# A change to a kernel

A Trainium2 kernel in raw Bass. Each change is traced through the code before it is run; then its result is given, and at the end why.

## The inputs

From the reference program:

~~~python
D_MODEL = 1024
BATCH = 1
SEQ = 512
DEPTH = 1
DEC_BATCH = 8
DEC_SEQ = 4
PAST_LEN = 256
PAGE_SIZE = 128
HEAD_DIM = 64
NSA_HEADS = D_MODEL // 128
NSA_KV_HEADS = 2
DSA_HEADS = D_MODEL // 128
DSA_KV_HEADS = 2
N_NSA_KV = 6
CMP_BLOCK = 32
CMP_STRIDE = 16
CMP_HIDDEN = 2 * HEAD_DIM
SEL_BLOCK = 64
N_SEL = 16
WINDOW = 512
IDX_HEADS = 4
IDX_DIM = 64
DSA_TOPK_MAX = 256
ROPE_THETA = 10000.0
Q_BLOCK = 128
EPS = 1e-6
NEG = -1e30
FORCED_SCORE = 1e4
IN_WIDTHS = (
    NSA_HEADS * HEAD_DIM,
    N_NSA_KV * NSA_KV_HEADS * HEAD_DIM,
    NSA_HEADS * 3,
    NSA_HEADS * HEAD_DIM,
    DSA_HEADS * HEAD_DIM,
    2 * DSA_KV_HEADS * HEAD_DIM,
    IDX_HEADS * IDX_DIM,
    IDX_DIM,
    IDX_HEADS,
    DSA_HEADS * HEAD_DIM,
    2 * D_MODEL,
)
IN_TOTAL = sum(IN_WIDTHS)
kernel_name = 'nsa_dsa_gated_hybrid_step'
_drawn_inputs = setup_inputs
def setup_inputs(seed: int = 0) -> dict:
    key = jax.random.key(seed)
    ks = jax.random.split(key, 20)
    f32 = jnp.float32
    n_pages = PAST_LEN // PAGE_SIZE
    n_used = DEC_BATCH * n_pages
    n_pool = n_used + (n_used + 3) // 4
    wb = min(WINDOW, PAST_LEN)
    width = NSA_HEADS * HEAD_DIM
    def nrm(k, shape, s=1.0):
        return jax.random.normal(k, shape, f32) * s
    page_table = jax.random.permutation(ks[0], n_pool)[:n_used].reshape(DEC_BATCH, n_pages).astype(jnp.int32)
    return {
        'x_prompt': nrm(ks[1], (BATCH, SEQ, D_MODEL)),
        'x_sample': nrm(ks[2], (DEC_BATCH, DEC_SEQ, D_MODEL)),
        'cache_nsa_kv': nrm(ks[3], (DEPTH, n_pool, PAGE_SIZE, 4, NSA_KV_HEADS, HEAD_DIM)),
        'cache_dsa_kv': nrm(ks[4], (DEPTH, n_pool, PAGE_SIZE, 2, DSA_KV_HEADS, HEAD_DIM)),
        'cache_dsa_idx_k': nrm(ks[5], (DEPTH, n_pool, PAGE_SIZE, IDX_DIM)),
        'state_nsa_win_kv': nrm(ks[6], (DEPTH, DEC_BATCH, wb, 2, NSA_KV_HEADS, HEAD_DIM)),
        'page_table': page_table,
        'c_prompt': nrm(ks[7], (BATCH, D_MODEL)),
        'c_sample': nrm(ks[8], (DEC_BATCH, D_MODEL)),
        'norm_g': 1.0 + nrm(ks[9], (DEPTH, D_MODEL), 0.02),
        'w_ada': nrm(ks[10], (DEPTH, D_MODEL, 3 * D_MODEL), 0.5 * D_MODEL ** -0.5),
        'b_ada': nrm(ks[11], (DEPTH, 3 * D_MODEL), 0.01),
        'w_in': nrm(ks[12], (DEPTH, D_MODEL, IN_TOTAL), D_MODEL ** -0.5),
        'cmp_pe': nrm(ks[13], (DEPTH, 2, CMP_BLOCK, HEAD_DIM), 0.1),
        'cmp_w1': nrm(ks[14], (DEPTH, 2, CMP_BLOCK * HEAD_DIM, CMP_HIDDEN), (CMP_BLOCK * HEAD_DIM) ** -0.5),
        'cmp_w2': nrm(ks[15], (DEPTH, 2, CMP_HIDDEN, HEAD_DIM), CMP_HIDDEN ** -0.5),
        'w_up_nsa': nrm(ks[16], (DEPTH, width, D_MODEL), width ** -0.5),
        'w_up_dsa': nrm(ks[17], (DEPTH, DSA_HEADS * HEAD_DIM, D_MODEL), (DSA_HEADS * HEAD_DIM) ** -0.5),
        'w_out': nrm(ks[18], (DEPTH, D_MODEL, D_MODEL), D_MODEL ** -0.5),
        'final_g': 1.0 + nrm(ks[19], (D_MODEL,), 0.02),
    }
def setup_inputs(seed=0):
    import zlib
    import numpy as np
    out = dict(_drawn_inputs(seed))
    spreads = {}
    factors = {'cache_nsa_kv': 4.409,
     'cache_dsa_kv': 2.688,
     'cache_dsa_idx_k': 3.016,
     'norm_g': 2.921,
     'b_ada': 4.218,
     'cmp_pe': 8.0,
     'cmp_w1': 3.86,
     'cmp_w2': 3.099,
     'final_g': 2.84}
    for name, (base, spread) in spreads.items():
        noise = np.random.default_rng([zlib.crc32(name.encode()), seed]).standard_normal(out[name].shape)
        drawn = base * np.exp(spread * noise) if base else spread * noise
        out[name] = jnp.asarray(drawn.astype(out[name].dtype))
    for name, factor in factors.items():
        out[name] = (out[name] * factor).astype(out[name].dtype)
    return out
~~~

## The kernel

This version passes the check below. Parts that the changes do not touch are left out, as marked.

~~~python
import math
from contextlib import ExitStack
import concourse.bass as bass
from concourse import mybir
F32 = mybir.dt.float32
F32R = mybir.dt.float32r
I32 = mybir.dt.int32
ALU = mybir.AluOpType
ACT = mybir.ActivationFunctionType
AX = mybir.AxisListType
P = 128
D = 1024
KT = D // P
SEQ = 512
NSEQ, NEW = 8, 4
NS = NSEQ * NEW
TOK = SEQ + NS
# ... lines 18 to 20 left out
NT = 5
HD = 64
# ... lines 23 to 31 left out
EPS = 1e-6
# ... lines 33 to 40 left out
STG = [0, 1, 0, 1, 2, 0]
BY_QUARTERS = (J_IDX, J_NQ, J_DQ)
ACT_READS = [1, 1, 1, 0, 1, 1]
CMP, SLC, WIN, DSA = range(4)
PLAIN, ROT, DSAQ = range(3)
G_JOBS = [("z", 0), ("z", 1)] + [(k, c) for c in range(2) for k in ("mn", "un", "md", "ud")] + [("y", 0), ("y", 1)]
JOBS = [("T", i) for i in range(6)] + G_JOBS
G_EVAC = {"z": "a", "mn": "a", "md": "a", "un": "v", "ud": "v", "y": "v"}
PIECES = [2 if k in ("un", "ud") else 4 for k, _ in JOBS]
FIRST = [sum(PIECES[:i]) for i in range(len(JOBS) + 1)]
def _plan_aux():
    aux = []
    def add(at, kind, n, e):
# ... lines 54 to 57 left out
    for kind, n, e in (("mod", (4, 0), "a"), ("qi", 0, "a"), ("modT", (4, 0), "v"), ("qi", 1, "v"), ("ki", 0, "a"),
                       ("si", 0, "v")):
        add(1, kind, n, e)
    for kind, n, e in (("cmpT", 0, "v"), ("cmpT", 1, "a"), ("k", SLC, "a"), ("kn", SLC, "v"), ("ikT", 0, "a"),
                       ("ikT", 1, "v"), ("ikT", 2, "a"), ("ikT", 3, "v")):
# ... lines 63 to 75 left out
    for kind, n, e in (("qs", ROT, "v"), ("hid", 0, "a"), ("mod", (4, 1), "a"), ("ck", 0, "v"), ("modT", (4, 1), "v")):
# ... lines 77 to 81 left out
    for kind, n, e in (("qs", DSAQ, "v"), ("hid", 1, "a"), ("mod", (5, 0), "a"), ("cvp", 0, "v"), ("cvs", 0, "a"),
                       ("cvs", 1, "v"), ("modT", (5, 0), "v")):
        add(4, kind, n, e)
    for kind, n, e in (("mod", (5, 1), "a"), ("selx", 0, "a"), ("selx", 1, "a"), ("modT", (5, 1), "v"),
                       ("grow", 0, "v"), ("grow", 1, "v"), ("k", WIN, "a"), ("kn", WIN, "v")):
# ... lines 87 to 109 left out
    kind, b = u[0], u[1]
# ... lines 111 to 123 left out
LOADS = []
# ... lines 125 to 129 left out
    for job, extra in ((1, [("ada", 4, 0)]), (2, []),
                       (3, [("cmpw", 0, 0), ("ada", 4, 1)]),
                       (4, [("cmpw", 1, 0), ("ada", 5, 0)]), (5, [("ada", 5, 1)])):
# ... lines 133 to 136 left out
    for job in range(7, len(JOBS)):
        weights(job)
_plan_loads()
TILES = (4, 0, 1, 2, 3)
SAMPLED = [i for i, x in enumerate(JOBS) if x[0] in "Ty"]
SAMPLES_AT = {0: (2, 2), SAMPLED[-2]: (1, 3)}
SLOTS = 2
FIRST_SLOTS, N_FIRST = 4, 8
# ... lines 145 to 150 stand in the diff
LOAD_AT = {key: i for i, key in enumerate(LOADS)}
N_DMAS = {"w": 1, "ada": 1, "cmpw": 1, "kv": 8}
def dmas_of(key):
    if key[0] == "w" and JOBS[key[1]][0] in ("un", "ud", "z"):
        return 2
    if key[0] == "kv" and key[1] == WIN:
# ... lines 157 to 160 left out
    at = 0
# ... lines 162 to 169 left out
def tables():
# ... lines 171 to 189 left out
    s4, g, j, tt = p // 32, p % 32 // 16, p % 16 // 4, p % 4
# ... lines 191 to 216 left out
def build(nc, a, o):
    ctx = ExitStack()
    with ctx:
        def sb(name, shape, dt=F32, st=ctx):
            return st.enter_context(nc.sbuf_tensor(name, shape, dt))
        def sem(name):
            return ctx.enter_context(nc.semaphore(name))
        tab = sb("tab", [P, NTAB])
        def tb(name, rows=P):
            return tab[0:rows, TAB[name][0]:TAB[name][1]]
        ident = tb("ident")
        hT = [sb(f"hT_{n}", [P, KT, TOK], F32R) for n in ("hi", "lo")]
        stage = [sb(f"stage{i}", [P, 2048]) for i in range(SLOTS)]
        whl = [[sb(f"w_{n}{i}", [P, 2, 512], F32R) for i in range(2)] for n in ("hi", "lo")]
# ... lines 231 to 239 left out
        norm = sb("norm_stats", [P, 32])
# ... lines 241 to 273 left out
        c_only = ExitStack()
        oT = sb("oT", [P, 8, TOK], F32, c_only)
# ... lines 276 to 278 left out
        prob = sb("prob", [P, 4, 2, SEQ], F32, c_only)
        oS = sb("o_sample", [P, 2, P], F32, c_only)
# ... lines 281 to 287 stand in the diff
        sg2 = sb("sig_d", [P, 4, TOK], F32, d)
        mt = sb("merged", [P, 4, TOK], F32, d)
        yb = sb("y", [P, NT, D], F32, d)
        fgb = sb("final_g", [P, D], F32, d)
        gateP = sb("gate_prompt", [P, D], F32, d)
        xs = stg[:, :, :].rearrange("p a n -> p (a n)")[:, 0:NT * D].rearrange("p (t n) -> p t n", t=NT)
# ... lines 294 to 296 left out
        ring = stage + [qT[q][:, :, :].rearrange("p j n -> p (j n)") for q in (PLAIN, ROT)]
# ... lines 298 to 303 left out
        gateS = sg2[:, :, :].rearrange("p a n -> p (a n)")[:, 0:2 * P]
# ... lines 305 to 307 left out
        bank = [psum[:, i, :] for i in range(8)]
        in_tab, in_tab2, in_c, in_small, in_w2, in_cached = sem("in_tab"), sem("in_tab2"), sem("in_c"), sem("in_small"), sem("in_w2"), sem("in_cached")
        in_x = [sem(f"in_x{t}") for t in range(NT)]
        in_pages = sem("in_pages")
        loaded = [sem(f"loaded{i}") for i in range(FIRST_SLOTS)]
        pe_freed = sem("pe_freed")
        hi_made, lo_made = sem("hi_made"), sem("lo_made")
        piece_used = sem("piece_used")
        act_step, dve_step, pool_step = sem("act_step"), sem("dve_step"), sem("pool_step")
        zeroed = sem("zeroed")
        csilu, c_turned, cT_made = sem("csilu"), sem("c_turned"), sem("cT_made")
        small_made = sem("small_made")
        mod_done, mod_copied = sem("mod_done"), sem("mod_copied")
        ab_done, ab_made = sem("ab_done"), sem("ab_made")
        squared, ms_made, rooted, xn_made = sem("squared"), sem("ms_made"), sem("rooted"), sem("xn_made")
        x_turned, h_made, h_hi, h_lo = sem("x_turned"), sem("h_made"), sem("h_hi"), sem("h_lo")
        t_done, t_dve, t_act, q_done = sem("t_done"), sem("t_dve"), sem("t_act"), sem("q_done")
        roped = sem("roped")
        aux_done, aux_act, aux_dve = sem("aux_done"), sem("aux_act"), sem("aux_dve")
        score_added = sem("score_added")
        sdots_weighted, sel_made = sem("sdots_weighted"), sem("sel_made")
        stored = {n: sem(f"stored_{n}") for n in ("idx", "kv", "dkv", "win", "old", "y")}
        s_done, masked, exped = sem("scores_done"), sem("masked"), sem("exped")
        r_made, scaled = sem("r_made"), sem("scaled")
        pt_done, pt_copied = sem("pt_done"), sem("pt_copied")
        pv_done, o_copied = sem("pv_done"), sem("o_copied")
        oS_laid, oS_turned = sem("oS_laid"), sem("oS_turned")
        g_done, g_act, g_dve = sem("g_done"), sem("g_act"), sem("g_dve")
        z_mul, oz_hi, oz_lo = sem("z_mul"), sem("oz_hi"), sem("oz_lo")
# ... lines 337 to 347 stand in the diff
        def sample_parts(job, w):
            if JOBS[job][0] == "y" or job == J_KV:
# ... lines 350 to 357 left out
        def rows(t):
            return NS if t == 4 else P
        def act_tiles(job, t):
            return 5 * sum(ACT_READS[:job]) + (place(t) + 1 if ACT_READS[job] else 0)
        def place(t):
            return TILES.index(t)
        def aux_wait(eng, kind, n):
            i = AUX_AT[(kind, n)]
            e = AUX[i][3]
            eng.wait_ge(aux_act if e == "a" else aux_dve, sum(x[3] == e for x in AUX[:i + 1]))
# ... lines 368 to 371 left out
        G0 = 6
        POOL_SPLITS = FIRST[G0]
        GA, GV = [0], [0]
        for kind, _ in G_JOBS:
            tiles = NT if kind == "y" else 4
            GA.append(GA[-1] + tiles * (G_EVAC[kind] == "a"))
            GV.append(GV[-1] + tiles * (G_EVAC[kind] == "v"))
        def g_read(eng, g, t):
            if G_EVAC[G_JOBS[g][0]] == "a":
                eng.wait_ge(g_act, GA[g] + t + 1)
            else:
                eng.wait_ge(g_dve, GV[g] + t + 1)
        def g_signals(g):
# ... lines 385 to 391 stand in the diff
                else:
                    eng.wait_ge(g_done, g_signals(g) + t // 2 + 1)
            elif t == 4:
                eng.wait_ge(q_done, 2 * SAMPLED.index(job) + 2)
            elif t == 3:
                eng.wait_ge(piece_used, FIRST[job + 1])
            elif g < 0:
                eng.wait_ge(t_done, 3 * job + t + 1)
            else:
                eng.wait_ge(g_done, g_signals(g) + t + 1)
# ... lines 402 to 405 left out
        def product(job, t):
            b = 4 * (job - G0) + t
            return psum[:, 2 * (b % 4):2 * (b % 4) + 2, 0:TOK // 2]
        def piece(n):
            job = max(j for j in range(len(JOBS)) if FIRST[j] <= n)
            q = n - FIRST[job]
# ... lines 412 to 417 stand in the diff
            kind = JOBS[key[1]][0]
            dst, hi = w_part(which, n, w), w_part(0, n, w)
            if kind == "T" or kind == "y":
                return [(dst, staged(key)[:, 2 * w * half:2 * w * half + 2 * w], hi)]
            m = {"z": 64, "un": 256, "ud": 256}.get(kind, P)
            src = staged(key)[:, :].rearrange("p (k n) -> p k n", n=2 * m)[:, :, half * m:half * m + m]
            return [(dst.rearrange("p (k n) -> p k n", n=m), src, hi.rearrange("p (k n) -> p k n", n=m))]
        def blocks_of(job):
            return 2 if JOBS[job][0] in ("un", "ud") else 1
        def h_part(x, k):
            return x[:, k, 0:SEQ] if k < KT else x[:, :, SEQ:TOK]
        def h_flat(i, k):
            return rope_b[:, i % 2, :] if k < KT else hS[:, :, :]
        def by_group(x):
            return x.rearrange("p (g j d) -> p g j d", g=2, j=4)
# ... lines 433 to 441 stand in the diff
            if kind == "ki":
                copy(kzi[0:64, 0, :], src[0:64, :])
# ... lines 444 to 481 left out
        def _(sp):
# ... lines 483 to 487 left out
            sp.dma_start(bada[:, :], a["b_ada"].rearrange("l (c n) -> (l c) n", c=6)).then_inc(in_small, 16)
            sp.dma_start(pages[:, :], a["page_table"].rearrange("s n -> (s n)").rearrange("(a n) -> a n", a=1)).then_inc(in_pages, 16)
# ... lines 490 to 492 left out
            def cached_rows(step):
                if step == 0:
                    sp.wait_ge(in_pages, 16)
                else:
                    sp.wait_ge(aux_done, AUX_AT[("ikT", 3) if step == 1 else ("raw", (0, 3))] + 1)
                for n in range(16):
# ... lines 499 to 502 left out
                    else:
                        v = cached[:, :].rearrange("p (s r c) -> p s r c", s=NSEQ, r=2)
                        h = n % NPAGE
                        sp.dma_start(v[64 * h:64 * h + 64, n // NPAGE, :, :],
                                     a["cache_nsa_kv"][0, pg, :, step - 1]
                                     .rearrange("a (q r) g d -> (a q) r (g d)", r=2)).then_inc(in_cached, 16)
            for i, key in enumerate(LOADS):
                kind, x, e = key
# ... lines 511 to 517 stand in the diff
                        if old[1] in SAMPLED:
                            sp.wait_ge(q_done, 2 * SAMPLED.index(old[1]) + old[2] + 1)
                    elif old[0] == "kv":
                        sp.wait_ge(pv_done, ORD[UNITS.index(("S", *old[1:]))] + 1)
                    elif old[0] == "cmpw":
                        sp.wait_ge(aux_done, AUX_AT[("hid", old[1])] + 1)
                    elif old[1] >= 4:
                        sp.wait_ge(aux_done, AUX_AT[("mod", old[1:])] + 1)
                    elif old[2]:
                        sp.wait_ge(mod_done, old[1] + 1)
# ... lines 528 to 534 stand in the diff
                        w = a["w_up_nsa" if job == "un" else "w_up_dsa"][0]
                        for g in range(2):
                            sp.dma_start(st[64 * g:64 * g + 64, :].rearrange("p (j n) -> p j n", j=4),
# ... lines 538 to 548 left out
                    if job == "z":
                        v = st[:, :].rearrange("p (k g n) -> p k g n", k=KT, g=2)
                        for g in range(2):
                            lo = at + 256 * g + P * e
# ... lines 553 to 569 left out
                else:
                    v = st[:, :].rearrange("p (n c) -> p n c", n=8)
                    if x == WIN:
                        sp.dma_start(v, a["state_nsa_win_kv"][0, 4 * e:4 * e + 4]
                                     .rearrange("s (h p) x g d -> p (s h) (x g d)", p=PAGE)).then_inc(loaded[s], 16)
                        continue
                    for n in range(8):
# ... lines 577 to 582 stand in the diff
            pool.memset(rT[:, :, R_PE[0]:R_PE[0] + 16], 0.0)
            pool.memset(rT[:, :, R_PE[1]:R_ALL], 0.0).then_inc(zeroed, 1)
            pool.memset(kzi[:, :, :], 0.0)
# ... lines 586 to 588 left out
            def stores(name, buf, n, m, prompt, sample):
                pool.dma_start(prompt, stg[:, buf, :].rearrange("p (t n) -> p t n", t=NT)[:, 0:4, n[0]:n[1]])\
                    .then_inc(stored[name], 16)
                pool.dma_start(sample, stg[0:NS, buf, 4 * 512 + m[0]:4 * 512 + m[1]]).then_inc(stored[name], 16)
            def split_lo(n):
                pool.wait_ge(hi_made, n + 1)
                arrived(pool, piece(n)[0])
                if n >= 2:
                    pool.wait_ge(piece_used, n - 1)
                for dst, src, hi in split_views(n, 1):
                    last = pool.tensor_tensor(dst, src, hi.bitcast(F32), ALU.subtract)
                last.then_inc(lo_made, 1)
            split_lo(0)
            split_lo(1)
            for job in range(6):
# ... lines 604 to 611 left out
                for t in TILES:
                    r = rows(t)
                    n = NT * job + place(t)
                    dst = stg[0:r, STG[job], 512 * t + c0:512 * t + c0 + HD * H]
                    rb = rope_b[0:r, n % 2, 0:HD * H]
                    if t == 4 and job in BY_QUARTERS:
                        dst, rb = stg_quarters(STG[job]), rope_b[:, n % 2, 0:P]
# ... lines 619 to 639 left out
            for u, unit in enumerate(UNITS):
# ... lines 641 to 645 left out
                if kind == "P":
                    n = NCP if b == CMP else P * (t + 1)
                    for g in range(2):
                        at = 3 * (4 * g + j) + b
                        pool.tensor_scalar(prob[:, u % 4, g, 0:n], prob[:, u % 4, g, 0:n], s[:, 6 + g:7 + g],
                                           1.0 if b == DSA else gates[:, t, at:at + 1], ALU.mult, ALU.mult)\
                            .then_inc(scaled, 1)
                else:
                    n = NCS if b == CMP else NKS
# ... lines 655 to 665 stand in the diff
        @block.tensor
        def _(pe):
            mm = pe.matmul
            def three(out, left, right, first, last, **kw):
                mm(out, left[0], right[0], start=first, stop=False, skip_group_check=True)
                mm(out, left[1], right[0], start=False, stop=False, skip_group_check=True)
                return mm(out, left[0], right[1], start=False, stop=last, skip_group_check=True)
# ... lines 673 to 722 left out
            def samples(job, e):
                left = hS
                if JOBS[job] == ("y", 0):
                    left = mS
                    pe.wait_ge(mT_lo, 4 * e + 4)
                    if not e:
                        g_read(pe, job - G0 - 1, 2)
                        g_read(pe, job - G0 - 2, 2)
                elif JOBS[job] == ("y", 1):
                    left = mS
                    if not e:
                        g_read(pe, job - G0 - 1, place(4))
                elif job and not e:
                    pe.wait_ge(t_dve, NT * (job - 1) + place(4) + 1)
                elif not job and not e:
                    pe.wait_ge(h_made, H_ORDER.index(4) + 1)
                _, _, w = piece(FIRST[job])
                arrived(pe, ("w", job, e))
                for k in range(4 * e, 4 * e + 4):
                    right = staged(("w", job, e))[:, w * (k % 4):w * (k % 4) + w]
                    for q, at, cols in sample_parts(job, right):
                        n = math.prod(cols.shape[1:])
                        out = bank[4][NS * q:NS * q + NS, at:at + n]
                        last = mm(out if len(cols.shape) == 2 else out.rearrange("p (g d) -> p g d", g=2),
                                  left[:, k, :], cols, start=(k == 0 and at == 0), stop=(k == KT - 1), skip_group_check=True)
                last.then_inc(q_done, 1)
            def token_major(job, left):
                for n in range(FIRST[job], FIRST[job + 1]):
                    pe.wait_ge(lo_made, n + 1)
# ... lines 752 to 758 left out
                    for e in range(2):
                        if q == SAMPLES_AT.get(job, (0, 2))[e]:
                            samples(job, e)
                    for t in range(4):
                        if q == 0 and 0 < job < G0:
                            pe.wait_ge(t_dve, NT * (job - 1) + place(t) + 1)
                        if q == 0 and job == 0:
                            pe.wait_ge(h_made, H_ORDER.index(t) + 1)
# ... lines 767 to 774 stand in the diff
                                         [w_part(x, n, w)[:, i * w:i * w + w] for x in range(2)],
                                         q == 0 and i == 0, final and i == 1)
                        if final and t < 3:
                            last.then_inc(t_done if job < G0 else g_done, 1)
                    last.then_inc(piece_used, 1)
                    if q == 0 and job == 0:
                        pe.wait_ge(h_made, H_ORDER.index(KT) + 1)
# ... lines 782 to 789 stand in the diff
                    g_read(pe, len(G_JOBS) - 4, 3)
                    pe.wait_ge(gate_spread, 1)
                    for k in range(KT):
                        mm(bank[5 + k // 4][:, P * (k % 4):P * (k % 4) + P], gate_p[:, k, :], ident, start=True, stop=True)
                else:
                    pe.wait_ge(gate_made, 1)
                for k in range(4):
                    last = mm(bank[7][NS * k:NS * k + NS, P * q:P * q + P], cT[:, 4 * q + k, :], ident, start=True,
                              stop=True)
                last.then_inc(gate_done, 1)
            def feature_major(job):
# ... lines 801 to 804 left out
                for n in range(FIRST[job], FIRST[job + 1]):
                    pe.wait_ge(lo_made, n + 1)
                    if n == FIRST[job] and kind in ("un", "ud"):
                        pe.wait_ge(oz_lo, 4 if kind == "un" else 8)
                    left = [w_part(x, n, 512).rearrange("p (k n) -> p k n", k=tiles) for x in range(2)]
# ... lines 810 to 834 left out
            def aux(slot):
                for i, (at, kind, n, _) in enumerate(AUX):
# ... lines 837 to 889 left out
                    elif kind in ("q", "qs"):
                        which, j = n if kind == "q" else (n, 0)
# ... lines 892 to 967 left out
            def scores(u):
# ... lines 969 to 981 left out
                elif kind == "P":
                    j, t = unit[2:]
                    left = qT[PLAIN if b == CMP else ROT if b < DSA else DSAQ][:, j, P * t:P * t + P]
# ... lines 985 to 989 left out
                elif kind == "K":
                    key = ("kv", b, unit[2])
# ... lines 992 to 997 left out
                else:
                    T = unit[2]
# ... lines 1000 to 1033 left out
            def values(u):
# ... lines 1035 to 1059 left out
                else:
                    T = unit[2]
# ... lines 1062 to 1069 left out
            def turn_samples(u):
                for w, n in LAST_OF.items():
                    if n == u and OWNERS[w][0] in "ND":
                        T = OWNERS[w][1]
# ... lines 1074 to 1077 left out
            for i in range(len(UNITS) + LAG + 3):
# ... lines 1079 to 1081 left out
                    turn(i - LAG)
                if 0 <= i - LAG - 1 < len(UNITS):
                    values(i - LAG - 1)
# ... lines 1085 to 1091 stand in the diff
        @block.scalar
        def _(act):
            A = act.activation
            told = {}
            latest = []
            def tell(s):
                told[id(s)] = told.get(id(s), 0) + 1
                latest[:] = [s, told[id(s)]]
                return s, 1
            def own():
                if latest:
                    act.wait_ge(*latest)
            def link(ins):
                ins.then_inc(*tell(act_step))
                own()
            for t in range(NT):
                src = a["x_sample"].rearrange("s t n -> (s t) n") if t == 4 else a["x_prompt"][0, P * t:P * t + P]
                act.dma_start(xs[0:rows(t), t, :], src).then_inc(in_x[t], 16)
            act.wait_ge(in_c, 32)
            A(rb_all[0:9, :], c_raw[0:9, :], ACT.Silu).then_inc(*tell(csilu))
            for t in range(NT):
# ... lines 1113 to 1115 left out
                A(rTs[0:rows(t), 0:4, :], xs[0:rows(t), t, :].rearrange("p (a n) -> p a n", a=4), ACT.Square,
                  accum_out=norm[0:rows(t), t:t + 1])\
# ... lines 1118 to 1120 left out
            A(norm[0:NS, 20:21], norm[0:NS, 12:13], ACT.Sqrt).then_inc(*tell(rooted))
            for c in range(4):
                act.wait_ge(mod_done, c + 1)
                if c == 3:
                    act.dma_start(tab[:, TAB_A:NTAB], a["tables"][:, TAB_A:NTAB]).then_inc(in_tab2, 16)
                    act.dma_start(w2[:, :, :], a["cmp_w2"][0].rearrange("s p d -> p s d")).then_inc(in_w2, 16)
                A(mod[:, 512 * c:512 * c + 512], bank[5 + c % 2][:, :], ACT.Copy).then_inc(*tell(mod_copied))
# ... lines 1128 to 1134 stand in the diff
                last.then_inc(*tell(hi_made))
            split_hi(0)
            split_hi(1)
            for i, k in enumerate(H_ORDER):
                act.wait_ge(h_made, i + 1)
                own()
                A(h_part(hT[0], k), h_flat(i, k), ACT.Copy).then_inc(*tell(h_hi))
# ... lines 1142 to 1158 left out
            def read_tiles(job):
# ... lines 1160 to 1169 left out
                for t in TILES:
# ... lines 1171 to 1174 left out
                    st = stg[0:r, STG[job], 512 * t:512 * t + 512]
# ... lines 1176 to 1233 left out
            for i in range(len(UNITS) + LAG):
# ... lines 1235 to 1252 left out
                if i < len(UNITS):
# ... lines 1254 to 1271 left out
                    else:
                        n = (P * (UNITS[i][3] + 1) if kind == "P" else NKS) if b != CMP else NCP if kind == "P" else NCS
                        for g in range(2 if kind == "P" else 1):
                            act.wait_ge(masked, SIG[i] + g + 1)
                            A(prob[:, i % 4, g, 0:n], src[g][:, 0:n], ACT.Exp, bias=s[:, 2 + g:3 + g],
                              scale=-1.0, accum_out=s[:, 4 + g:5 + g]).then_inc(*tell(exped))
            for job in range(G0, len(JOBS)):
                g = job - G0
                kind, c = JOBS[job]
                if kind == "mn" and c == 0:
# ... lines 1282 to 1286 left out
                    act.dma_start(fgb[:, :], a["final_g"].rearrange("(a n) -> a n", a=1).to_broadcast([P, D]))\
                        .then_inc(in_fg, 16)
                for t in range(4 if kind != "y" else 0):
                    if t % blocks_of(job) == 0:
                        split_hi(FIRST[job] + t // blocks_of(job) + 2)
                    if kind == "z":
# ... lines 1293 to 1299 left out
                        A(oz[0][:, n, :], oT[:, n, :], ACT.Copy).then_inc(*tell(oz_hi))
                    elif kind in ("mn", "md"):
                        tile_ready(act, job, t)
                        own()
                        if c == 1:
                            act.wait_ge(g_dve, GV[g - 3] + t + 1)
                        A(part(sg if kind == "mn" else sg2, t), product(job, t), ACT.Sigmoid).then_inc(*tell(g_act))
                    elif kind == "ud":
                        act.wait_ge(m_made, 4 * c + t + 1)
                        own()
                        A(mT[0][:, 4 * c + t, :], mt[:, t, :], ACT.Copy).then_inc(*tell(mT_hi))
# ... lines 1311 to 1330 stand in the diff
        def _(dve):
            told = {}
            latest = []
            def tell(s):
                told[id(s)] = told.get(id(s), 0) + 1
                latest[:] = [s, told[id(s)]]
                return s, 1
            def own():
                if latest:
                    dve.wait_ge(*latest)
            def link(ins):
                ins.then_inc(*tell(dve_step))
                own()
            tt, ts, stt, cp = dve.tensor_tensor, dve.tensor_scalar, dve.scalar_tensor_tensor, dve.tensor_copy
            dve.wait_ge(c_turned, 1)
            dve.wait_ge(zeroed, 1)
            cp(cT[:, :, 0:9], bank[5][:, 0:72].rearrange("p (k n) -> p k n", k=KT)).then_inc(*tell(cT_made))
# ... lines 1348 to 1352 left out
            dve.wait_ge(squared, NT)
# ... lines 1354 to 1373 left out
            for i, k in enumerate(H_ORDER):
                if k == KT:
                    dve.wait_ge(x_turned, 1)
                    own()
                    tmp = h_flat(i, k).rearrange("p k (s t) -> p k s t", s=NSEQ)
# ... lines 1379 to 1439 left out
            def aux(slot):
                for i, (at, kind, n, e) in enumerate(AUX):
# ... lines 1442 to 1464 left out
                    if kind == "modT":
# ... lines 1466 to 1468 left out
                        dst = gateT[:, 4 * (c - 4):4 * (c - 4) + 4, :]
# ... lines 1470 to 1487 left out
                    elif kind == "si":
# ... lines 1489 to 1491 left out
                        dst = bass.AP(iqz.tensor, iqz.offset, [iqz.ap[0], [NS, 4], [P + NEW, NSEQ], [1, NEW]])
# ... lines 1493 to 1529 left out
            def mask_max(u):
# ... lines 1531 to 1552 left out
                else:
                    T = UNITS[u][2]
# ... lines 1555 to 1632 left out
            for job in range(G0, len(JOBS)):
# ... lines 1634 to 1639 left out
                for t in range(4 if kind != "y" else 0):
                    if t % blocks_of(job) == 0:
                        split_lo(FIRST[job] + t // blocks_of(job) + 2)
                    if kind == "z":
# ... lines 1644 to 1647 left out
                        tt(x, x, zs[:, n % 2, :], ALU.mult).then_inc(*tell(z_mul))
                        own()
                        dve.wait_ge(oz_hi, n + 1)
                        tt(oz[1][:, n, :], x, oz[0][:, n, :].bitcast(F32), ALU.subtract).then_inc(*tell(oz_lo))
                    elif kind in ("un", "ud"):
                        gate = sg if kind == "un" else sg2
                        dst = mt if kind == "un" else gate
# ... lines 1655 to 1659 left out
                        tt(part(dst, t), product(job, t), part(gate, t), ALU.mult).then_inc(*tell(g_dve))
                        if kind == "ud":
                            own()
                            tt(mt[:, t, :], mt[:, t, :], gate[:, t, :], ALU.add).then_inc(*tell(m_made))
                            own()
                            cp(mS[:, 4 * c + t, :], mt[:, t, SEQ:TOK])
                            dve.wait_ge(mT_hi, 4 * c + t + 1)
                            tt(mT[1][:, 4 * c + t, :], mt[:, t, :], mT[0][:, 4 * c + t, :].bitcast(F32),
                               ALU.subtract).then_inc(*tell(mT_lo))
# ... lines 1669 to 1719 stand in the diff
          "c_prompt", "c_sample", "norm_g", "w_ada", "b_ada", "w_in", "cmp_pe", "cmp_w1", "cmp_w2", "w_up_nsa",
          "w_up_dsa", "w_out", "final_g"]
OUTPUTS = [("y_p", (1, SEQ, D)), ("y_s", (NSEQ, NEW, D)), ("nsa_p", (1, 1, SEQ, 4, 2, HD)),
# ... lines 1723 to 1740 left out
~~~

## The check

Each version is built for the chip and then run in the instruction-level simulator with its race detector on. The run must end, and the outputs must be finite and agree with the reference within bounds. A version can fail by a data race, a semaphore race, a deadlock, NaN or inf, wrong values, a read of memory that it has not written, or a refusal by the build. The simulator fills memory that was never written with NaN and refuses most reads of bytes that still belong to an earlier tile.

## Change 1, to the kernel above

~~~diff
--- before.py
+++ after.py
@@ -145,6 +145,8 @@
 H_ORDER = [0, 1, KT, *range(2, KT)]
 CACHED_BEFORE = [("w", 1, 0), ("w", 3, 0), ("cmpw", 1, 0)]
 def slot(i):
+    if LOADS[i][:2] == ("w", len(JOBS) - 1):
+        return 2 + LOADS[i][2]
     return i % (FIRST_SLOTS if i < N_FIRST else SLOTS)
 def before_in_slot(i):
     return max((k for k in range(i) if slot(k) == slot(i)), default=None)
@@ -281,7 +283,10 @@
         c_only.close()
         abc.close()
         d = ctx
-        oz = [sb(f"oz_{n}", [P, 8, TOK], F32R, d) for n in ("hi", "lo")]
+        oz_only = ExitStack()
+        oz = [sb(f"oz_{n}", [P, 8, TOK], F32R, oz_only) for n in ("hi", "lo")]
+        oz_only.close()
+        w_last = sb("w_last", [P, 2, 8 * TOK], F32, d)[:, :, 0:2048]
         zs = sb("silu_z", [P, 2, TOK], F32, d)
         mT = [sb(f"mT_{n}", [P, KT, TOK], F32R, d) for n in ("hi", "lo")]
         sg = sb("sig_n", [P, 4, TOK], F32, d)
@@ -337,11 +342,15 @@
         m_made, mT_hi, mT_lo = sem("m_made"), sem("mT_hi"), sem("mT_lo")
         in_fg, in_xy = sem("in_fg"), sem("in_xy")
         gate_spread, gate_done, gate_made = sem("gate_spread"), sem("gate_done"), sem("gate_made")
-        y_sum, y_sq, y_ms, y_root, y_out = sem("y_sum"), sem("y_sq"), sem("y_ms"), sem("y_root"), sem("y_out")
+        y_sum, y_sq, y_ms, y_root, y_rec = sem("y_sum"), sem("y_sq"), sem("y_ms"), sem("y_root"), sem("y_rec")
+        y_scaled, y_left, y_right = sem("y_scaled"), sem("y_left"), sem("y_right")
+        LAST = len(JOBS) - 1
         def arrived(eng, key):
             i = LOAD_AT[key]
             eng.wait_ge(loaded[slot(i)], 16 * sum(dmas_of(LOADS[k]) for k in range(i + 1) if slot(k) == slot(i)))
         def staged(key):
+            if key[:2] == ("w", LAST):
+                return w_last[:, key[2], :]
             return ring[slot(LOAD_AT[key])]
         def stg_quarters(buf):
             return stg[:, buf, 4 * 512:4 * 512 + P]
@@ -385,7 +394,9 @@
             return sum({"y": 3, "un": 2, "ud": 2}.get(k, 0) for k, _ in G_JOBS[:g])
         def tile_ready(eng, job, t):
             g = job - G0
-            if g >= 0 and G_JOBS[g][0] != "y":
+            if job == LAST and t < 4:
+                eng.wait_ge(g_done, g_signals(g) + t + 1)
+            elif g >= 0 and G_JOBS[g][0] != "y":
                 each = blocks_of(job)
                 if t % each == each - 1:
                     eng.wait_ge(piece_used, FIRST[job] + t // each + 1)
@@ -412,6 +423,9 @@
             w = T_JOBS[JOBS[job][1]][1] if JOBS[job][0] == "T" else 512
             return ("w", job, q // 2), q % 2, w
         def w_part(which, n, w):
+            if n >= FIRST[LAST]:
+                at = 1024 * (n - FIRST[LAST])
+                return hT[which][:, :, :].rearrange("p k n -> p (k n)")[:, at:at + 1024]
             return whl[which][n % 2][:, :, :].rearrange("p k n -> p (k n)")[:, 0:2 * w]
         def split_views(n, which):
             key, half, w = piece(n)
@@ -433,9 +447,11 @@
         def by_pair(x):
             return x.rearrange("p (j g d) -> p g j d", g=2, j=4)
         def before_evac(job):
-            return range(FIRST[job] + 2, min(FIRST[job + 1] + 1, FIRST[-1]))
+            if job >= LAST - 1:
+                return range(FIRST[job] + 2, FIRST[-1]) if job < LAST else ()
+            return range(FIRST[job] + 2, FIRST[job + 1] + 1)
         def after_evac(job):
-            return range(min(FIRST[job + 1] + 1, FIRST[-1]), min(FIRST[job + 1] + 2, FIRST[-1]))
+            return range(FIRST[job + 1] + 1, FIRST[job + 1] + 2) if job < LAST - 1 else ()
         def moves(kind, n, src, copy):
             if kind == "qi":
                 return copy(qTi[:, n, 0:SEQ], src[:, :])
@@ -511,7 +527,9 @@
                 if key in CACHED_BEFORE:
                     cached_rows(CACHED_BEFORE.index(key))
                 former = before_in_slot(i)
-                if former is not None:
+                if kind == "w" and x == LAST:
+                    sp.wait_ge(piece_used, FIRST[LAST - 1])
+                elif former is not None:
                     old = LOADS[former]
                     if old[0] == "w":
                         sp.wait_ge(lo_made, FIRST[old[1]] + 2 * old[2] + 2)
@@ -528,7 +546,7 @@
                     else:
                         sp.wait_ge(pe_freed, old[1] + 1)
                 s = slot(i)
-                st = ring[s]
+                st = staged(key)
                 if kind == "w":
                     job, c = JOBS[x]
                     if job in ("un", "ud"):
@@ -577,6 +595,12 @@
                         pg = bass.ds(page(8 * e + n), 1)
                         src = a["cache_nsa_kv"][0, pg, :, 2:4] if x == SLC else a["cache_dsa_kv"][0, pg]
                         sp.dma_start(v[:, n, :], src.rearrange("a p x g d -> (a p) (x g d)")).then_inc(loaded[s], 16)
+            for t in TILES:
+                dst = o["y_s"].rearrange("s t n -> (s t) n") if t == 4 else o["y_p"][0, P * t:P * t + P]
+                sp.wait_ge(y_left, place(t) + 1)
+                sp.dma_start(dst[:, 0:512], yb[0:rows(t), t, 0:512]).then_inc(stored["y"], 16)
+                sp.wait_ge(y_right, place(t) + 1)
+                sp.dma_start(dst[:, 512:1024], yb[0:rows(t), t, 512:1024]).then_inc(stored["y"], 16)
         @block.gpsimd
         def _(pool):
             pool.memset(cT[:, :, :], 0.0)
@@ -655,11 +679,12 @@
                     pool.tensor_scalar(prob[:, u % 4, 0, 0:n], prob[:, u % 4, 0, 0:n], s[:, 6:7],
                                        1.0 if b == DSA else grow[:, j, b:b + 1], ALU.mult, ALU.mult)\
                         .then_inc(scaled, 1)
+            pool.wait_ge(in_fg, 16)
             for t in TILES:
-                pool.wait_ge(y_out, place(t) + 1)
-                dst = o["y_s"].rearrange("s t n -> (s t) n") if t == 4 else o["y_p"][0, P * t:P * t + P]
-                pool.dma_start(dst, yb[0:rows(t), t, :]).then_inc(stored["y"], 16)
-            pool.wait_ge(stored["y"], 16 * NT)
+                pool.wait_ge(y_sq, place(t) + 1)
+                y = yb[0:rows(t), t, 0:512]
+                pool.tensor_tensor(y, y, fgb[0:rows(t), 0:512], ALU.mult).then_inc(y_scaled, 1)
+            pool.wait_ge(stored["y"], 32 * NT)
             for name in ("idx", "kv", "dkv", "win"):
                 pool.wait_ge(stored[name], 32)
             pool.wait_ge(stored["old"], 16)
@@ -767,8 +792,6 @@
                         if q == 0 and JOBS[job] == ("y", 0):
                             g_read(pe, job - G0 - 1, t // 2)
                             g_read(pe, job - G0 - 2, t // 2)
-                        if q == 0 and JOBS[job] == ("y", 1):
-                            g_read(pe, job - G0 - 1, place(t))
                         for i in range(2):
                             k = 2 * q + i
                             last = three(bank[t][:, 0:w], [x[:, k, P * t:P * t + P] for x in left],
@@ -782,8 +805,23 @@
                         turn_x(7)
                     elif q == 0 and job < G0:
                         aux(job)
-                    if JOBS[job] == ("y", 0) and q < 2:
-                        residual_gate(q)
+                    if JOBS[job] == ("y", 0) and q in (1, 2):
+                        residual_gate(q - 1)
+            def last_job(left):
+                job, w = LAST, 512
+                samples(job, 0)
+                samples(job, 1)
+                for t in range(4):
+                    g_read(pe, job - G0 - 1, place(t))
+                    for q in range(4):
+                        n = FIRST[job] + q
+                        if t == 0:
+                            pe.wait_ge(lo_made, n + 1)
+                        for i in range(2):
+                            k = 2 * q + i
+                            last = three(bank[t][:, :], [x[:, k, P * t:P * t + P] for x in left],
+                                         [w_part(x, n, w)[:, i * w:i * w + w] for x in range(2)], k == 0, k == KT - 1)
+                    last.then_inc(g_done, 1)
             def residual_gate(q):
                 if q == 0:
                     g_read(pe, len(G_JOBS) - 3, 3)
@@ -1085,7 +1123,9 @@
                 turn_samples(i - LAG - 2)
             pe.wait_ge(exped, SIG[-1])
             for job in range(G0, len(JOBS)):
-                if JOBS[job][0] == "y":
+                if job == LAST:
+                    last_job(mT)
+                elif JOBS[job][0] == "y":
                     token_major(job, mT)
                 else:
                     feature_major(job)
@@ -1128,7 +1168,9 @@
             def split_hi(n):
                 own()
                 arrived(act, piece(n)[0])
-                if n >= 2:
+                if n >= FIRST[LAST]:
+                    act.wait_ge(piece_used, FIRST[LAST - 1])
+                elif n >= 2:
                     act.wait_ge(piece_used, n - 1)
                 for dst, src, _ in split_views(n, 0):
                     last = A(dst, src, ACT.Copy)
@@ -1311,20 +1353,21 @@
                 if kind == "y":
                     for n in before_evac(job):
                         split_hi(n)
-                    for i in range(NT + c):
-                        if i < NT:
-                            t = TILES[i]
-                            r = rows(t)
-                            act.wait_ge(y_sum, NT * c + i + 1)
+                    for i, t in enumerate(TILES):
+                        r = rows(t)
+                        act.wait_ge(y_sum, NT * c + i + 1)
+                        own()
+                        A(mt[0:r, 0, 0:512], yb[0:r, t, 512 * c:512 * c + 512], ACT.Square,
+                          accum_out=norm[0:r, 2 * t + c:2 * t + c + 1]).then_inc(*tell(y_sq))
+                        if c:
                             own()
-                            A(mt[0:r, 0, 0:512], yb[0:r, t, 512 * c:512 * c + 512], ACT.Square,
-                              accum_out=norm[0:r, 2 * t + c:2 * t + c + 1]).then_inc(*tell(y_sq))
-                        if c and i:
-                            t = TILES[i - 1]
-                            r = rows(t)
-                            own()
-                            act.wait_ge(y_ms, i)
-                            A(norm[0:r, 18 + t:19 + t], norm[0:r, 12 + t:13 + t], ACT.Sqrt).then_inc(*tell(y_root))
+                            act.wait_ge(y_ms, i + 1)
+                            A(norm[0:r, 18 + t:19 + t], norm[0:r, 2 * t + 1:2 * t + 2], ACT.Sqrt, scale=1.0 / D,
+                              bias=norm[0:r, 12 + t:13 + t]).then_inc(*tell(y_root))
+                            act.wait_ge(y_scaled, i + 1)
+                            act.wait_ge(y_rec, i + 1)
+                            A(yb[0:r, t, 0:512], yb[0:r, t, 0:512], ACT.Copy, scale=norm[0:r, 24 + t:25 + t])\
+                                .then_inc(*tell(y_left))
                     for n in after_evac(job):
                         split_hi(n)
         @block.vector
@@ -1669,51 +1712,43 @@
                 if kind == "y":
                     for n in before_evac(job):
                         split_lo(n)
-                        if job == len(JOBS) - 2 and n == FIRST[job] + 2:
+                        if n == FIRST[job] + 3:
                             dve.wait_ge(gate_done, 1)
                             cp(gateP[:, 0:512], bank[5][:, :])
                             cp(gateP[:, 512:1024], bank[6][:, :])
                             cp(gateS[:, 0:P], bank[7][:, 0:P]).then_inc(*tell(gate_made))
-                            dve.wait_ge(gate_done, 2)
-                            link(cp(gateS[:, P:2 * P], bank[7][:, P:2 * P]))
                     if c == 0:
+                        dve.wait_ge(gate_done, 2)
+                        link(cp(gateS[:, P:2 * P], bank[7][:, P:2 * P]))
                         dve.wait_ge(in_xy, 16 * NT)
-                    for i in range(NT + 2 * c):
-                        if i < NT:
-                            t = TILES[i]
-                            r = rows(t)
-                            tile_ready(dve, job, t)
+                    for i, t in enumerate(TILES):
+                        r = rows(t)
+                        if c:
+                            dve.wait_ge(y_sq, i + 1)
+                            ts(norm[0:r, 12 + t:13 + t], norm[0:r, 2 * t:2 * t + 1], 1.0 / D, EPS, ALU.mult, ALU.add)\
+                                .then_inc(*tell(y_ms))
+                        tile_ready(dve, job, t)
+                        own()
+                        tmp = sg[0:r, i % 4, 0:512]
+                        if t < 4:
+                            x = tt(tmp, bank[t][:, :], gateP[:, 512 * c:512 * c + 512], ALU.mult)
+                        else:
+                            for q in range(4):
+                                x = tt(tmp[:, P * q:P * q + P], bank[4][NS * q:NS * q + NS, 0:P],
+                                       gateS[NS * q:NS * q + NS, P * c:P * c + P], ALU.mult)
+                        x.then_inc(*tell(g_dve))
+                        dve.wait_ge(g_dve, GV[g] + i + 1)
+                        y = yb[0:r, t, 512 * c:512 * c + 512]
+                        tt(y, y, tmp, ALU.add).then_inc(*tell(y_sum))
+                        if c:
+                            dve.wait_ge(y_root, i + 1)
+                            dve.reciprocal(norm[0:r, 24 + t:25 + t], norm[0:r, 18 + t:19 + t])\
+                                .then_inc(*tell(y_rec))
                             own()
-                            tmp = sg[0:r, i % 4, 0:512]
-                            if t < 4:
-                                x = tt(tmp, bank[t][:, :], gateP[:, 512 * c:512 * c + 512], ALU.mult)
-                            else:
-                                for q in range(4):
-                                    x = tt(tmp[:, P * q:P * q + P], bank[4][NS * q:NS * q + NS, 0:P],
-                                           gateS[NS * q:NS * q + NS, P * c:P * c + P], ALU.mult)
-                            x.then_inc(*tell(g_dve))
-                            dve.wait_ge(g_dve, GV[g] + i + 1)
-                            y = yb[0:r, t, 512 * c:512 * c + 512]
-                            tt(y, y, tmp, ALU.add).then_inc(*tell(y_sum))
-                        if c and 0 <= i - 1 < NT:
-                            t = TILES[i - 1]
-                            r = rows(t)
-                            own()
-                            dve.wait_ge(y_sq, NT + i)
-                            link(tt(norm[0:r, 12 + t:13 + t], norm[0:r, 2 * t:2 * t + 1],
-                                    norm[0:r, 2 * t + 1:2 * t + 2], ALU.add))
-                            ts(norm[0:r, 12 + t:13 + t], norm[0:r, 12 + t:13 + t], 1.0 / D, EPS, ALU.mult, ALU.add)\
-                                .then_inc(*tell(y_ms))
-                        if c and i >= 2:
-                            t = TILES[i - 2]
-                            r = rows(t)
-                            own()
-                            dve.wait_ge(y_root, i - 1)
-                            link(dve.reciprocal(norm[0:r, 24 + t:25 + t], norm[0:r, 18 + t:19 + t]))
-                            if i == 2:
+                            if i == 0:
                                 dve.wait_ge(in_fg, 16)
-                            stt(out=yb[0:r, t, :], in0=yb[0:r, t, :], scalar=norm[0:r, 24 + t:25 + t],
-                                in1=fgb[0:r, :], op0=ALU.mult, op1=ALU.mult).then_inc(*tell(y_out))
+                            stt(out=y, in0=y, scalar=norm[0:r, 24 + t:25 + t], in1=fgb[0:r, 512:1024], op0=ALU.mult,
+                                op1=ALU.mult).then_inc(*tell(y_right))
                     for n in after_evac(job):
                         split_lo(n)
 INPUTS = ["x_prompt", "x_sample", "cache_nsa_kv", "cache_dsa_kv", "cache_dsa_idx_k", "state_nsa_win_kv", "page_table",
~~~

### Trace

1. Hunks, in order.
- `slot`: the last job's two loads take `loaded[2]`, `loaded[3]`.
- `oz_only` is closed and `w_last` is allocated in its place.
- New semaphores `y_rec`, `y_scaled`, `y_left`, `y_right`; `y_out` goes. `staged` maps LAST to `w_last`.
- `tile_ready`: LAST waits on `g_done` per tile.
- `w_part`: LAST pieces live in `hT`.
- `before_evac`/`after_evac`: all LAST pieces are split in the job before.
- SP: LAST loads wait on `piece_used`; SP stores y in halves.
- Pool: scales the left half of y by `fgb`.
- PE: `last_job` runs tile by tile, banks 0 to 4; `residual_gate` moves one piece later.
- ACT: `split_hi` wait; the y loop with Square, Sqrt and Copy.
- DVE: gate copies move; the y loop is rewritten.

2. Space. Each `oz` is 8 * 544 * 4 = 17408 bytes per partition, 34816 for both. `w_last` is [P, 2, 4352] fp32, also 34816, so nothing after it shifts. Each half holds 2048 of 4352 words.

3. Is `oz` still read when `w_last` is loaded? SP waits `piece_used >= FIRST[LAST-1]`. PE has then finished every un and ud piece, the readers of `oz`. PE had waited on `oz_lo` 8, and DVE's subtract had waited on `oz_hi`. All earlier accesses precede the load.

4. Is `hT` free for the split weights? Piece q takes columns 1024q to 1024q+1023, so at most 4096 of 4352. ACT waits `piece_used >= FIRST[LAST-1]` before the hi writes. The later y jobs use `mT` and `mS`, so the h products are finished. The low half is written on DVE, whose `split_lo` is left out; it is unchanged. A low write needs the high piece, so an edge from `hi_made` would carry the order.

5. Does a wait need `piece_used` beyond FIRST[LAST]? `last_job` never increments it. ACT's changed branch asks only FIRST[LAST-1]. Pool's printed `split_lo` asks n-1, but `POOL_SPLITS = FIRST[G0]` and its loop covers the first six jobs. DVE's own version is in the left-out lines; a wait on n-1 there would hang at q = 2, but no printed line shows one, so this stays an uncertainty. `tile_ready` for LAST no longer reaches the `t == 3` branch that asks `FIRST[job + 1]`, because its first branch takes t < 4.

6. Load counts. `arrived` sums `dmas_of` over equal slots, and slots 2 and 3 are otherwise used by the first eight loads only. The last load adds 16 on each after them. Removing LAST from `i % SLOTS` affects no later load, as none follows. SP takes `st = staged(key)`, the same buffer as the readers.

7. Splits. ud at t = 0, 2 makes pieces F and F+1 of y0, with F = FIRST[LAST-1]. `before_evac(y0)` gives F+2 to F+7, six pieces; y1 gives none, and `after_evac` gives none for either. Every piece is made once, in order, as `lo_made >= n + 1` needs. For job 5 the ranges are the old ones, as the old `min` did not bind there.

8. Can the gate copies hang? PE: q=0, q=1, `residual_gate(0)`, q=2, `residual_gate(1)`, q=3. DVE makes F+2 after piece F is used, makes F+3 after F+1 is used, then waits `gate_done` 1. PE issues that after q=1 without needing F+2. DVE copies and raises `gate_made` 1, which `residual_gate(1)` awaits. DVE goes on to F+4 to F+7, whose loads need only piece_used F. It then waits `gate_done` 2, issued after q=2. No cycle. Bank 7 is written again only after `gate_made`, and read again after `gate_done` 2, so PE and DVE do not meet there.

9. PE's last job. `samples(job, 0)` waits `g_read(..., place(4))` = GV+1 for bank 4. For t = 0, place is 1, so GV+2; for t = 3, place is 4, so GV+5. Each bank is drained before its restart. Within tile t, `k == 0` starts and k = 7 stops. `lo_made` is awaited at t = 0 for all four pieces. `g_done` rises 4 times. `g_signals(LAST)` counts three from y0, matching its t < 3 signals, so DVE's base+t+1 fits. The PSUM rule of a first matmul clearing its bank and quadrants is kept, one group per bank and quadrant.

10. DVE loop, c = 1, i = 0 (t = 4, 32 rows). `y_sq` 1 was raised in c = 0 after the left Square, so `norm[2t]` is complete. `norm[12+t] = left/D + EPS`, `y_ms` 1. `tile_ready` waits `q_done`; product in `sg` slot 0, `g_dve`, add, `y_sum` 6. ACT waits 6, Squares into `norm[2t+1]`, own, waits `y_ms` 1, Sqrt of right/D + bias, `y_root` 1. DVE waits 1, reciprocal, own, then stt on the right half. `y_root` follows the Square's completion through own, so the right half is no longer being read. The arithmetic is sqrt((left+right)/D + EPS), as before. Middle, i = 2: values 3, 8, 3. Last, i = 4: 5, 10, 5; `sg` slot 0 is reused after own. ACT waits for nothing DVE holds back.

11. Left half. Pool waits `in_fg` and `y_sq` place+1. Could it multiply before the Square read it? The first five `y_sq` increments are c = 0 in TILES order, so each is that tile's left Square. ACT's Copy waits `y_scaled` i+1 and `y_rec` i+1, then `y_left`. DVE at that time touches only columns 512:1024. Pool operands are SBUF. The Trainium skill's page "ScalarE: Activation LUTs" allows a per-partition scale operand; whether this builder takes it with Copy is a small risk, and Sqrt with a pointer bias is likewise a form the engine has.

12. Scratch. ACT's Square writes `mt[:, 0]`; DVE's last reads of `mt` precede the `y_sum` it waits for, and ACT's own read precedes `own()`. `norm` columns 0-9, 12-16, 18-22, 24-28 are disjoint within 32.

13. Stores. SP waits `y_left` then `y_right` per place and adds 32 per tile; the final wait is 32 * 5 = 160. As the skill page "DMA: Bandwidth & Descriptors" says, intermediate values prove nothing; here only the full total is awaited. SP's stores come after all its loads, and no engine needs SP after them except Pool's final wait.

14. Weighing. No printed line gives a failure. The riskiest new access is the split into `hT`, closed by `act.wait_ge(piece_used, FIRST[LAST - 1])` with `hi_made` behind it. The remaining doubt is the unseen DVE `split_lo` and the Copy with pointer scale. The forecast is that the kernel passes.

Verdict before the run: it passes the check (chance of passing: 77 in 100).

### Result

The version passed the check.

## Why change 1 passed

A near version deadlocked:

~~~text
DeadlockException: Deadlock detected!
simulate(): machine quiescent with 11 timeline(s) still parked — deadlock:
  Core 0: ACT is stuck at I-7441 (Activation, kernel.py:1174): piece_used (Sem119) is 60 and must be >= 61. Everything found on this core that adds to it has run; PE I-6137 (Matmult, kernel.py:697) is the last in program order.
  Core 0: DVE is stuck at I-9199 (EventSemaphore, just before kernel.py:1437): hi_made (Sem117) is 62 and must be >= 63. ACT I-7441 (Activation, kernel.py:1174) would add 1, but ACT is stuck at it; 1 more instruction would add to it.
[cut]
~~~

From that version to this one:

~~~diff
--- before.py
+++ after.py
@@ -1169,5 +1169,7 @@
                 own()
                 arrived(act, piece(n)[0])
-                if n >= 2:
+                if n >= FIRST[LAST]:
+                    act.wait_ge(piece_used, FIRST[LAST - 1])
+                elif n >= 2:
                     act.wait_ge(piece_used, n - 1)
                 for dst, src, _ in split_views(n, 0):
~~~

The easiest place to break was the split of the last job's pieces. `last_job` raises `g_done` per tile and never `piece_used`, while every piece of that job is now made in the job before, in `before_evac`.

From the printed lists, `FIRST[LAST - 1]` is 56, `FIRST[LAST]` is 60 and the total is 64. PE therefore stops `piece_used` at 60. The old rule `act.wait_ge(piece_used, n - 1)` asks 59, 60, 61 and 62 for pieces 60 to 63, so piece 62 can never be made.

The near version shows this. ACT is stuck with `piece_used` at 60 and needing 61. `hi_made` stands at 62 (pieces 0 to 61), and DVE waits for 63. PE's instruction is named as the last that adds.

The changed branch waits only for `FIRST[LAST - 1]`, which is enough. The last pieces go to `hT`, each in its own 1024 columns, not to the alternating `whl` buffers. By count 56 every product that reads `hT` is done, since the y jobs use `mT` and `mS`. The deciding rule comes from the code: a wait must not exceed what its increments can reach. The message confirms it. Nothing here was run on a chip.

The trace in hindsight. Step 5 decided it: it asked for any wait above `FIRST[LAST]`, saw that `last_job` never increments `piece_used`, and found ACT's branch asking only `FIRST[LAST-1]`, that is 56 against a final 60. Step 4 gave the other half, that `hT` is free at that count. Step 14 named the very line that the near version lacks.

Step 5 left DVE's `split_lo` open because its lines are left out; the pass shows that it holds no unreachable wait in the simulator. The builder's acceptance of Copy with a per-partition scale, doubted in step 11, is settled too. Step 6 rests partly on the load order, whose planning lines are left out.

To carry over. When a change makes pieces ahead and their consumer stops raising the semaphore that recycled buffers, compare the largest value each producer waits for with the total the consumer can reach, and check that the weaker wait still covers the last reader of the new buffer.
